# A change to a kernel

A Trainium2 kernel in raw Bass for eight cores. Each change is traced through the code before it is run; then its result is given, and at the end why.

## The inputs

From the reference program:

~~~python
D_MODEL = 2048
BATCH = 1
SEQ = 16384
DEPTH = 1
MIX_WIDTH = D_MODEL
A_HEAD_DIM = 128
A_WIDTH = MIX_WIDTH // 2
A_HEADS = A_WIDTH // A_HEAD_DIM
A_PATTERNS = ((128, 1), (512, 4), (2048, 16))
B_HEAD_DIM = 64
B_WIDTH = MIX_WIDTH - A_WIDTH
B_HEADS = B_WIDTH // B_HEAD_DIM
B_KV_HEADS = 2
B_GROUP = B_HEADS // B_KV_HEADS
B_KV_WIDTH = B_KV_HEADS * B_HEAD_DIM
B_WINDOW = 128
IN_WIDTH = 3 * A_WIDTH + B_WIDTH + 2 * B_KV_WIDTH
FF_MULTIPLE = 256
D_FF = ((8 * D_MODEL + 3 * FF_MULTIPLE - 1) // (3 * FF_MULTIPLE)) * FF_MULTIPLE
BLOCK = 128
ROPE_THETA = 10000.0
ALPHA = (2 * DEPTH) ** 0.25
BETA = (8 * DEPTH) ** -0.25
LN_EPS = 1e-5
RMS_EPS = 1e-6
kernel_name = "hymba_dilated_sinkswa_deepnorm_swiglu"
def setup_inputs(seed: int = 0) -> dict:
    key = jax.random.key(seed)
    ks = jax.random.split(key, 14)
    f32 = jnp.float32
    x = jax.random.normal(ks[0], (BATCH, SEQ, D_MODEL), f32)
    col_scale = jnp.asarray(np.concatenate([
        np.ones(2 * A_WIDTH, np.float32), np.full(A_WIDTH, BETA, np.float32),
        np.ones(B_WIDTH + B_KV_WIDTH, np.float32), np.full(B_KV_WIDTH, BETA, np.float32)]))
    w_in = jax.random.normal(ks[1], (DEPTH, D_MODEL, IN_WIDTH), f32) * (D_MODEL ** -0.5) * col_scale
    b_in = 0.02 * jax.random.normal(ks[2], (DEPTH, IN_WIDTH), f32)
    sinks = 0.5 * jax.random.normal(ks[3], (DEPTH, B_HEADS), f32)
    g_mix_a = 1.0 + 0.02 * jax.random.normal(ks[4], (DEPTH, A_WIDTH), f32)
    g_mix_b = 1.0 + 0.02 * jax.random.normal(ks[5], (DEPTH, B_WIDTH), f32)
    w_out = jax.random.normal(ks[6], (DEPTH, MIX_WIDTH, D_MODEL), f32) * (MIX_WIDTH ** -0.5) * BETA
    ln1_g = 1.0 + 0.02 * jax.random.normal(ks[7], (DEPTH, D_MODEL), f32)
    ln1_b = 0.02 * jax.random.normal(ks[8], (DEPTH, D_MODEL), f32)
    w_up = jax.random.normal(ks[9], (DEPTH, D_MODEL, 2 * D_FF), f32) * (D_MODEL ** -0.5) * BETA
    w_down = jax.random.normal(ks[10], (DEPTH, D_FF, D_MODEL), f32) * (D_FF ** -0.5) * BETA
    ln2_g = 1.0 + 0.02 * jax.random.normal(ks[11], (DEPTH, D_MODEL), f32)
    ln2_b = 0.02 * jax.random.normal(ks[12], (DEPTH, D_MODEL), f32)
    return {"x": x, "w_in": w_in, "b_in": b_in, "sinks": sinks, "g_mix_a": g_mix_a,
            "g_mix_b": g_mix_b, "w_out": w_out, "ln1_g": ln1_g, "ln1_b": ln1_b,
            "w_up": w_up, "w_down": w_down, "ln2_g": ln2_g, "ln2_b": ln2_b}
~~~

## The kernel

This version passes the check below. Parts that the changes do not touch are left out, as marked.

~~~python
import math
from contextlib import ExitStack
import numpy as np
import concourse.bass as bass
import concourse.mybir as mybir
from concourse.bass_utils import run_bass_kernel_spmd
F32 = mybir.dt.float32
BF16 = mybir.dt.bfloat16
AF = mybir.ActivationFunctionType
ALU = mybir.AluOpType
NCORES = 8
S = 16384
D = 2048
TOK = S // NCORES
KC = D // 128
DFF = 5632
FC = DFF // 128
# ... lines 18 to 21 left out
TS = 512
NT = TOK // TS
ROW = 1024
HALO = 66
class Prog:
# ... lines 27 to 29 left out
    def wait_ge(self, sem, value):
        if value > self.passed.get(sem, 0):
            self.passed[sem] = value
            self.eng.wait_ge(sem, value)
# ... lines 34 to 82 left out
    return si // 32, (si % 32) // 2, si % 2 == 0
SQ_B = [162, 165, 168, 171, 177, 178, 179, 180]
SQ_A = [184 + i // 2 for i in range(8)]
# ... lines 86 to 97 stand in the diff
    nc = bass.Bass("TRN2", target_bir_lowering=False)
    dt = nc.dram_tensor
    xT_d = dt("xT", [2, 4, 128, KC * 512], F32, kind="ExternalInput").ap()
# ... lines 101 to 112 left out
    wup_d = dt("wup", [FC, 128, KC * 256], F32, kind="ExternalInput").ap()
# ... lines 114 to 120 left out
    ys_d = dt("ys", [KC, 128, TOK], BF16, kind="Internal").ap()
    z_d = dt("zs", [KC, 128, 2 * TS], F32, kind="Internal").ap()
    x1s_d = dt("x1s", [KC, 128, TOK], F32, kind="Internal").ap()
    stack = ExitStack()
    with stack:
# ... lines 126 to 130 left out
        def sem(name):
            return stack.enter_context(nc.semaphore(name))
        def sems(name, n):
            return [sem("%s%d" % (name, i)) for i in range(n)]
        def at(o, n, dty):
            nel = n * (2 if dty == F32 else 1)
            assert o + nel <= ARENA_EL, (o, nel)
            v = arena[:, o:o + nel]
            return v.bitcast(F32) if dty == F32 else v
# ... lines 140 to 147 left out
        IDENT, PERMA, PERMB, ONES = (cst[:, i * 128:(i + 1) * 128] for i in range(4))
# ... lines 149 to 200 left out
        k1 = [take(17 * 128, BF16), at(o_bva, 17 * 128, BF16)]
        maskA = at(o_w + 2 * KC * 128, 12 * 512, BF16)
        qa = [at(h_base + i * 512, 512, BF16) for i in range(2)]
        psum = [[at(h_base + 1024 + (3 * i + j) * 512, 512, BF16) for j in range(3)] for i in range(2)]
        cur["o"] = h_base + FC * ROW
        o_xr = cur["o"]
        xr = ring(TS, F32, 4)
        o_r8 = cur["o"]
        sq = ring(TS, BF16, 2)
        zb = ring(TS, BF16, 2)
        rs = ring(TS, F32, 2)
        acc = [[at(o_r8 + (2 * h + i) * ROW, TS, F32) for i in range(2)] for h in range(2)]
        o_wk = cur["o"]
        wk = ring(TS, F32, 4)
        o_sg = cur["o"]
        sg = ring(TS, F32, 2)
        wk2 = wk + sg
# ... lines 218 to 229 stand in the diff
        sq1 = take(TS, F32)
        za = zr + [at(h_base + i * ROW, TS, F32) for i in range(4)]
        hrow = [at(h_base + (f + 12) % FC * ROW, 2 * TS, BF16) for f in range(FC)]
        yt_o = (h_base + 4 * ROW, o_w2)
        yt = [[at(o + c * TS, TS, BF16) for c in range(KC)] for o in yt_o]
        wo = [at(h_base + (12 + 2 * n) * ROW, KC * 128, BF16) for n in range(KC)]
        wv = [at(h_base + (20 + 4 * i) * ROW, KC * 256, BF16) for i in range(2)]
        o_z = o_x + 2 * KC * TS
        a11, a12, a21, a22 = (at(o_x + i * 4096, 4096, BF16) for i in range(4))
        s1, s2, s5 = (at(o_z + i * ROW, 4096, BF16) for i in (12, 8, 4))
        s6, s7 = a21, a12
        u1, u6 = (at(o_sg + i * ROW, 1024, BF16) for i in range(2))
        u3, u4, u7 = (at(o_xr + i * ROW, 1024, BF16) for i in range(3))
        c22 = [at(o_r8 + i * ROW, TS, F32) for i in range(2)]
        m2s, c11 = (at(o_r8 + i * ROW, TS, F32) for i in (2, 3))
        g21 = xr[3]
        zrow = [at(h_base + i * ROW, TS, F32) for i in range(12)]
        w_in, xh_in, xo_in = sems("w_in", 9), [sems("xh_in%d_" % t, 2) for t in range(4)], sems("xo_in", 4)
        ropeA_in, ropeB_in = sems("ropeA_in", 4), sems("ropeB_in", 4)
        cst_in, binb_in, bva_in, small_in = sem("cst_in"), sem("binb_in"), sem("bva_in"), sem("small_in")
        vx3_in, vrb_in, vww_in = sem("vx3_in"), sem("vrb_in"), sem("vww_in")
        maskA_in, maskB_in = sem("maskA_in"), sem("maskB_in")
        k0_out, v0_out, o_out = sems("k0_out", 4), sems("v0_out", 3), sems("o_out", 2)
        ysB_out, yro_out = sems("ysB_out", 2), sems("yro_out", 4)
        kT_in, v_in = sems("kT_in", 2), sems("v_in", 2)
        y_in, wo_in, xr_in = sems("y_in", 2), sems("wo_in", 4), sems("xr_in", 4)
        wk_out, wk_in, zd_out = sems("wk_out", 6), sems("wk_in", 4), sems("zd_out", 4)
        w2_in, wv_in, out_out = sems("w2_in", 3), sems("wv_in", 2), sem("out_out")
        acc_full, acc_act, acc_val = sem("acc_full"), sem("acc_act"), sem("acc_val")
        rot_full, rope_dve = sem("rot_full"), sem("rope_dve")
        vt_full, vt_copied, gmix_set, esink_set = sem("vt_full"), sem("vt_copied"), sem("gmix_set"), sem("esink_set")
        sb_full, sb_exp, sb_mask = sem("sb_full"), sem("sb_exp"), sem("sb_mask")
        ob_full, lb_sum, lb_inv, yb_set = sem("ob_full"), sem("lb_sum"), sem("lb_inv"), sem("yb_set")
        q_full, q_dve, k1_set = sem("q_full"), sem("q_dve"), sem("k1_set")
        sa_full, sa_exp, sa_mask, pv_full = sem("sa_full"), sem("sa_exp"), sem("sa_mask"), sem("pv_full")
        la_inv, ya_set = sem("la_inv"), sem("ya_set")
# ... lines 266 to 271 stand in the diff
        dn_full, r_set, zz_set, zsq_set, acc_set = (sem(n) for n in ("dn_full", "r_set", "zz_set", "zsq_set", "acc_set"))
        cast_set, tot_full, ln2_dve, ln2_act, ln2_pool, mc_set = (
            sem(n) for n in ("cast_set", "tot_full", "ln2_dve", "ln2_act", "ln2_pool", "mc_set"))
        pe, act, dve, pool, sp = Prog(nc.tensor), Prog(nc.scalar), Prog(nc.vector), Prog(nc.gpsimd), Prog(nc.sync)
        scale_a, scale_b = 1.0 / math.sqrt(128.0), 1.0 / math.sqrt(64.0)
        def x_cols(half, tt, kc, lo, hi):
            if half == 0:
                return xh[tt][kc // 8][:, (kc % 8) * 512 + lo:(kc % 8) * 512 + hi]
            return xo[tt][:, kc * 512 + lo:kc * 512 + hi]
# ... lines 281 to 284 left out
        def like(ap, dst):
            return ap if len(dst.shape) == 2 else ap.rearrange("p (a b) -> p a b", a=dst.shape[1])
# ... lines 287 to 335 left out
        def pe_tile(n):
# ... lines 337 to 346 left out
            if kind in VALUES:
                half, tt, s0 = int(kind == "v1"), b // 4, (b % 4) * 128
# ... lines 349 to 397 left out
        def pe_turn_v():
            pe.wait_ge(acc_act, ACT_NO[NO["vb", 0, 3]])
            for i in range(3):
                if i:
                    pe.wait_ge(vt_copied, i)
                for j in range(min(8, 17 - 8 * i)):
                    b = 8 * i + j - 1
                    src = vbh if b < 0 else vTB[:, 128 * b:128 * b + 128]
                    ins = nc.tensor.transpose(PT[:, j * 128:(j + 1) * 128], src, IDENT)
                ins.then_inc(vt_full, 1)
        def pe_score_b(si):
# ... lines 409 to 413 left out
            for e in range(2):
                s = 2 * si + e
                lo, hi = 64 * e, 64 * e + 64
# ... lines 417 to 491 left out
        def pe_sums_a(r):
# ... lines 493 to 497 left out
            for j in range(3):
                ins = nc.tensor.matmul(LA, ONES, psum[r % 2][j], start=(j == 0), stop=(j == 2))
            ins.then_inc(l_full, 1)
        def pe_square_sum(t, j):
# ... lines 502 to 509 left out
                pe.wait_ge(rt_set, 4 * t + 1)
            elif j == 0 and t == 0:
                pe.wait_ge(q_dve, 4 * 31 + 3)
            elif j == 0 and t == 1:
# ... lines 514 to 520 stand in the diff
        def stat_banks(i):
            return (banks[3], banks[4]) if i % 2 == 1 else (banks[5], banks[6])
# ... lines 523 to 529 stand in the diff
            elif n == 0 and t == 1:
# ... lines 531 to 538 stand in the diff
            return zrow[4 + n] if n < 8 else zrow[n - 8] if n < 12 else zr[n - 12]
        def up_block(g, b):
            p, f = g // FC, g % FC
            w = wv[f] if g < 2 else w2[f % 2]
            return w[:, b * 1024:(b + 1) * 1024]
        def pe_out_part(t, n, lo, hi, begins, ends):
            k = 16 * t + n
            pe.wait_ge(wo_in[n // 4], 64)
            pe.wait_ge(sc_set, 16 * t + (8 if lo == 8 else 16))
# ... lines 548 to 553 left out
            elif begins:
                pe.wait_ge(z_set, k - 2 if n else k)
            for kc in range(lo, hi):
                ins = nc.tensor.matmul(banks[n % 3], wo[n][:, kc * 128:(kc + 1) * 128], yt[t % 2][kc],
                                       start=(begins and kc == lo), stop=(ends and kc == hi - 1))
            if ends:
                ins.then_inc(o_full, 1)
        def pe_up(g, j):
            ba, bb, bc, bd = banks[0], banks[1], banks[2], banks[7]
            pb, w, x = ((ba, u1, s1), (bb, up_block(g, 0), s2), (bc, up_block(g, 3), s5), (bd, u6, s6), (ba, u7, s7),
                        (bb, u4, a22), (bc, u3, a11))[j]
            p = g // FC
            if j == 0:
# ... lines 567 to 570 left out
                else:
                    pe.wait_ge(xs_pool, 12)
                if f_of(g) == 0 and p == 0:
                    pe.wait_ge(z_set, 64)
# ... lines 575 to 600 left out
        def pe_totals(c):
            s0, s1 = stat_banks(c)
# ... lines 603 to 607 left out
            nc.tensor.matmul(s1, ONES, accb[1], start=True, stop=True).then_inc(tot_full, 1)
# ... lines 609 to 625 left out
        def pe_program():
# ... lines 627 to 673 left out
            for t in range(NT):
                for n in range(KC):
                    if t == 0 and n < 3:
# ... lines 677 to 684 stand in the diff
                                pe_square_sum(t + 1, 8 * (1 - g) + j)
            for f in range(FC):
# ... lines 687 to 693 stand in the diff
                for j in range(7):
                    pe_up(FC + f, j)
                    if f < 2 and j == 0:
# ... lines 697 to 705 left out
        def act_evict(n):
# ... lines 707 to 709 left out
            src = banks[bank_of(n)][:, 0:w]
            act.wait_ge(binb_in, 16)
            act.wait_ge(acc_full, n + 1)
            if kind in TURNED:
                r = TURN_NO[n] - 1
                dst = pre[r % 2][:, 0:w]
# ... lines 716 to 718 left out
            else:
                dst = vbh if kind == "vh" else by_block(vTB, b)
            nc.scalar.activation(out=dst, in_=like(src, dst), func=AF.Identity, bias=binb[:, ch:ch + 1],
# ... lines 722 to 745 left out
        def act_query_a(r):
# ... lines 747 to 749 left out
            nc.scalar.copy(out=qa[r % 2].rearrange("p (a m) -> p a m", a=4), in_=by4(qr[r % 3])).then_inc(qa_set, 1)
# ... lines 751 to 758 left out
        def act_square(t, j):
            c = CH_ORDER[j]
            if t == 0:
                dst = first_sq[j % 8]
                if j < 8:
                    act.wait_ge(y_in[0], 16)
                    act.wait_ge(q_full, 28)
                    act.wait_ge(q_dve, 4 * 31 if j >= 4 else 4 * 28)
                else:
# ... lines 768 to 776 stand in the diff
            act.wait_ge(ss_full, 16 * t + 8 * (2 - g))
            if t:
                act.wait_ge(sc_set, 16 * (t - 1) + 8 * (2 - g))
# ... lines 780 to 782 left out
                                 scale=1.0).then_inc(rt_set, 1)
            act.wait_ge(rt_set, e + 1)
            nc.scalar.activation(out=rs[g], in_=rs[g], func=AF.Exp, scale=-0.5).then_inc(rt_set, 1)
# ... lines 786 to 801 stand in the diff
            nc.scalar.activation(out=vr, in_=vr, func=AF.Exp, scale=-0.5).then_inc(fin_act, 1)
        def ln1_slot(t, n):
            k = 16 * t + n
# ... lines 805 to 807 left out
        def act_ln1(t, n):
# ... lines 809 to 813 left out
            nc.scalar.dma_start(out=x1s_d[n, :, t * TS:(t + 1) * TS], in_=wk2[s]).then_inc(wk_out[s], 16)
        def act_up_copy(g, i):
            src, dst = ((banks[0], c22[g % 2]), (banks[1], m2s), (banks[2], c11))[i]
            act.wait_ge(m_full, 7 * g + i + 1)
            if g == 0:
                act.wait_ge(st_full, 64)
# ... lines 820 to 828 left out
            nc.scalar.copy(out=dst, in_=src).then_inc(copy_set, 1)
        def act_silu(g, i):
            act.wait_ge(comb_set, 6 * g + 5)
            if i == 0:
                if g:
                    act.wait_ge(h_set, 2 * g)
                else:
                    act.wait_ge(z_set, 64)
# ... lines 837 to 839 left out
        def act_residual(j):
            n = (j // 2) if j < 32 else TAIL[j - 32][0]
            k = 64 + j
            act.wait_ge(xr_in[k % 4], 16 * (k // 4 + 1))
# ... lines 844 to 859 left out
        def act_sum_squares(p, j, n, h):
            z = zz_of(p, n, h)
            act.wait_ge(zz_set, j + 1)
            if n == 0:
                if p == 0:
                    act.wait_ge(st_full, 64)
# ... lines 866 to 868 left out
                nc.scalar.copy(out=acc[h][0], in_=z).then_inc(zsq_set, 1)
                nc.scalar.activation(out=acc[h][1], in_=z, func=AF.Square).then_inc(zsq_set, 1)
# ... lines 871 to 876 left out
            else:
                q = sq1
                act.wait_ge(fin_dve, 12)
                act.wait_ge(acc_set, acc_no(j - 1))
            nc.scalar.activation(out=q, in_=z, func=AF.Square).then_inc(zsq_set, 1)
        def act_ln2(m):
# ... lines 883 to 888 left out
            nc.scalar.dma_start(out=outT_d[n, :, t * TS:(t + 1) * TS], in_=z).then_inc(wk_out[m % 4], 16)
        def act_tail_copies(h):
            act.wait_ge(fin_act, 3 * (6 + h) + 3)
            act.wait_ge(dn_full, 62)
            for i in range(2):
                nc.scalar.copy(out=mc[h][i], in_=stat_banks(h)[i]).then_inc(mc_set, 1)
# ... lines 895 to 902 left out
        def act_program():
# ... lines 904 to 918 left out
            for u in range(200):
# ... lines 920 to 935 left out
                    if SQ_A[j] == u:
                        act_square(0, 8 + j)
                if u == ROOT_A:
# ... lines 939 to 947 stand in the diff
                                act_square(t + 1, 8 * (1 - g) + j)
                        if t + 1 < NT and ROOT_STEP[g] == n:
                            act_root(t + 1, g)
                    for i in range(KC):
                        if t and LN1_STEP[t - 1][i] == n:
                            act_ln1(t - 1, i)
            for f in range(FC):
                act_up_copy(f, 0)
                if f == 0:
                    act_finish(3, sq1)
# ... lines 958 to 963 left out
            for i in range(32):
# ... lines 965 to 967 left out
                nc.scalar.dma_start(out=z_d[n, :, h * TS:(h + 1) * TS], in_=zz_of(0, n, h)).then_inc(zd_out[i % 4], 16)
# ... lines 969 to 971 left out
            for f in range(FC):
                act_up_copy(FC + f, 0)
                if f < 2:
                    act_finish(4 + f, sq1)
# ... lines 976 to 1002 left out
        def dve_turn(n):
# ... lines 1004 to 1019 left out
            nc.vector.tensor_tensor(out=a_, in0=p_, in1=tab[:, 0:w], op=ALU.mult).then_inc(rope_dve, 1)
            dve.wait_ge(rot_full, r + 1)
            dve.wait_ge(rope_dve, 3 * r)
            nc.vector.tensor_tensor(out=b_, in0=q_, in1=tab[:, w:2 * w], op=ALU.mult).then_inc(rope_dve, 1)
# ... lines 1024 to 1029 left out
            dst = turned_to(n)
            dve.wait_ge(rope_dve, 3 * r + 2)
            nc.vector.tensor_tensor(out=dst, in0=like(a_, dst), in1=like(b_, dst), op=ALU.add).then_inc(rope_dve, 1)
        def dve_value(n):
            kind, g, m = TILES[n]
            c = 16 * g + m
            if kind == "v0":
                dst = spill_v[c % 12]
                dve.wait_ge(v0_out[c // 4 % 3], 64 * (c // 12))
            else:
                dst = spill_o[c % 8]
# ... lines 1041 to 1054 left out
        def dve_sums_b(b):
# ... lines 1056 to 1059 left out
            nc.vector.tensor_tensor(out=l_.rearrange("p (j q) -> p j q", j=4), in0=PB[6][:].rearrange("p (j q) -> p j q", j=4),
                                    in1=sink, op=ALU.add).then_inc(lb_sum, 1)
        def dve_finish_b(b):
# ... lines 1063 to 1065 left out
            nc.vector.tensor_tensor(out=yv, in0=PB[5][:].rearrange("p (a w) -> p a w", w=32),
                                    in1=l_.rearrange("p (a w) -> p a w", w=32), op=ALU.mult).then_inc(yb_set, 1)
        def dve_query(r, part):
# ... lines 1069 to 1072 left out
            if part == 0:
# ... lines 1074 to 1078 left out
                nc.vector.scalar_tensor_tensor(out=a_, in0=qb_, scalar=bias, in1=cs, op0=ALU.add,
                                               op1=ALU.mult).then_inc(q_dve, 1)
                nc.vector.scalar_tensor_tensor(out=b_[0:64, :], in0=qb_[64:128, :], scalar=bias[64:128], in1=sn[64:128, :],
                                               op0=ALU.add, op1=ALU.mult).then_inc(q_dve, 1)
            elif part == 1:
                nc.vector.scalar_tensor_tensor(out=b_[64:128, :], in0=qb_[0:64, :], scalar=bias[0:64], in1=sn[0:64, :],
                                               op0=ALU.add, op1=ALU.mult).then_inc(q_dve, 1)
# ... lines 1086 to 1092 left out
        def dve_turn_k(h, c):
# ... lines 1094 to 1098 left out
            src = kT[h % 2]
            if c == 0:
                nc.vector.tensor_copy(out=k1[h % 2][:, 0:128].rearrange("p (c i) -> p c i", c=4),
                                      in_=src[:, 0:TOK].rearrange("p (c w) -> p c w", c=4)[:, :, 480:512]).then_inc(k1_set, 1)
            nc.vector.tensor_copy(out=k1[h % 2][:, 128:].rearrange("p (b c i) -> p c b i", b=16, c=4)[:, c, :, :],
                                  in_=src[:, TOK + 512 * c:TOK + 512 * c + 512].rearrange("p (b i) -> p b i",
                                                                                          b=16)).then_inc(k1_set, 1)
        def dve_mask_a(u):
# ... lines 1107 to 1110 left out
            nc.vector.tensor_tensor(out=pba[i], in0=pba[i], in1=maskA[:, mi * 512:(mi + 1) * 512],
                                    op=ALU.mult).then_inc(sa_mask, 1)
        def dve_product(r):
            c = r - r // 4 - 1
            if r % 4 and c >= 4:
                dve.wait_ge(yro_out[c % 4], 16 * (c // 4))
            dve.wait_ge(la_inv, 2 * r + 2)
            nc.vector.tensor_tensor(out=y0_of(r), in0=OA[r % 2], in1=lsb[r % 2], op=ALU.mult).then_inc(ya_set, 1)
        def dve_square(j):
            c = CH_ORDER[j]
            if j < 8:
                dve.wait_ge(y_in[0], 16)
                dve.wait_ge(q_full, 28)
                dve.wait_ge(q_dve, 4 * 31 if j >= 4 else 4 * 28)
            else:
                dve.wait_ge(ya_set, 4 * c + 1)
                dve.wait_ge(ss_full, j - 7)
            nc.vector.tensor_tensor(out=first_sq[j % 8], in0=yt[0][c], in1=yt[0][c], op=ALU.mult).then_inc(sqd_set, 1)
        def dve_scale(t, i):
# ... lines 1130 to 1133 left out
            nc.vector.scalar_tensor_tensor(out=yt[t % 2][c], in0=yt[t % 2][c], scalar=gmix[:, c:c + 1], in1=rs[g],
                                           op0=ALU.mult, op1=ALU.mult).then_inc(sc_set, 1)
        def dve_out(k):
            dve.wait_ge(xr_in[k % 4], 16 * (k // 4 + 1))
# ... lines 1138 to 1150 stand in the diff
        def dve_ln1(t, n):
            k, (s, use) = 16 * t + n, ln1_slot(t, n)
            mu, vr = stat_banks(t)
            dve.wait_ge(wk_out[s], 16 * use)
            if k < 6:
                dve.wait_ge(ss_full, 16)
            dve.wait_ge(x_set, min(max(k - 5, 0), 32))
            dve.wait_ge(fin_act, 3 * t + 3)
            nc.vector.tensor_tensor(out=wk2[s], in0=z_of(t, n), in1=mu, op=ALU.subtract).then_inc(ln1_dve, 1)
            dve.wait_ge(ln1_dve, 2 * k + 1)
            nc.vector.tensor_tensor(out=wk2[s], in0=wk2[s], in1=vr, op=ALU.mult).then_inc(ln1_dve, 1)
        def dve_up(g, i):
            t_ = c22[g % 2]
            if i == 0:
                dve.wait_ge(copy_set, 3 * g + 3)
                nc.vector.tensor_tensor(out=m2s, in0=m2s, in1=c11, op=ALU.add).then_inc(comb_set, 1)
# ... lines 1167 to 1169 left out
            elif i == 2:
                dve.wait_ge(comb_set, 6 * g + 2)
                dve.wait_ge(m_full, 7 * g + 4)
                nc.vector.tensor_tensor(out=t_, in0=t_, in1=banks[7], op=ALU.add).then_inc(comb_set, 1)
# ... lines 1174 to 1176 left out
            elif i == 4:
                dve.wait_ge(comb_set, 6 * g + 4)
                dve.wait_ge(m_full, 7 * g + 6)
                nc.vector.tensor_tensor(out=c11, in0=c11, in1=banks[1], op=ALU.add).then_inc(comb_set, 1)
            else:
                dve.wait_ge(comb_set, 6 * g + 3)
                dve.wait_ge(m_full, 7 * g + 7)
                nc.vector.tensor_tensor(out=t_, in0=t_, in1=banks[2], op=ALU.add).then_inc(comb_set, 1)
        def dve_gate(g, i):
            f = f_of(g)
            if i == 0:
                dve.wait_ge(gate_set, 2 * g + 2)
                nc.vector.tensor_tensor(out=hrow[f][:, 0:TS], in0=banks[2], in1=c11, op=ALU.mult).then_inc(h_set, 1)
            else:
                dve.wait_ge(gate_set, 2 * g + 1)
                dve.wait_ge(comb_set, 6 * g + 6)
                nc.vector.tensor_tensor(out=hrow[f][:, TS:2 * TS], in0=c22[g % 2], in1=g21, op=ALU.mult).then_inc(h_set, 1)
        def dve_weights(g, i):
            b11, b12, b21, b22 = (up_block(g, b) for b in range(4))
            dst, x, y, op, product = ((u1, b11, b22, ALU.add, 1), (u6, b11, b12, ALU.add, 4), (u7, b21, b22, ALU.add, 5),
                                      (u4, b21, b11, ALU.subtract, 6), (u3, b12, b22, ALU.subtract, 7))[i]
            if g < 2:
                dve.wait_ge(wv_in[g], 16)
# ... lines 1200 to 1205 left out
            elif g == 0:
                dve.wait_ge(z_set, 64)
# ... lines 1208 to 1213 left out
            nc.vector.tensor_tensor(out=dst, in0=x, in1=y, op=op).then_inc(us_set, 1)
# ... lines 1215 to 1217 left out
        def dve_x_sum(p, i, q):
            dst, x, y, op = (v if e == 3 else v[:, q * 1024:(q + 1) * 1024] for e, v in enumerate(x_sum(i)))
# ... lines 1220 to 1249 left out
        def dve_cast(c):
# ... lines 1251 to 1257 left out
            if c == 3:
                dve.wait_ge(fin_dve, 14)
            for j in range(2):
                nc.vector.tensor_copy(out=accb[j], in_=acc[h][j]).then_inc(cast_set, 1)
        def dve_ln2(m):
            h, n = m // 16, m % 16
            mu, vr = stat_banks(h)
            z = wk[m % 4]
            dve.wait_ge(fin_act, 3 * (4 + h) + 3)
            dve.wait_ge(wk_in[m % 4], 16 * (8 + m // 4 + 1))
            nc.vector.tensor_tensor(out=z, in0=z, in1=mu, op=ALU.subtract).then_inc(ln2_dve, 1)
            dve.wait_ge(ln2_dve, 2 * m + 1)
            nc.vector.tensor_tensor(out=z, in0=z, in1=vr, op=ALU.mult).then_inc(ln2_dve, 1)
        def dve_tail(h, n):
            if n % 3 == 2:
                return
            mu, vr = stat_banks(h)
            z, k = zz_of(1, n, h), 64 + 2 * (11 * h + n - n // 3)
            dve.wait_ge(mc_set, 2 * h + 2)
            nc.vector.tensor_tensor(out=z, in0=z, in1=mu, op=ALU.subtract).then_inc(ln2_dve, 1)
            dve.wait_ge(ln2_dve, k + 1)
            nc.vector.tensor_tensor(out=z, in0=z, in1=vr, op=ALU.mult).then_inc(ln2_dve, 1)
        def dve_program():
            for n in range(HALO):
                if n and TILES[n - 1][0] in TURNED:
                    dve_turn(n - 1)
                if n == 48:
                    dve.wait_ge(small_in, 64)
                    nc.vector.tensor_scalar(out=gmix, in0=gmix, scalar1=32.0, scalar2=None, op0=ALU.mult).then_inc(gmix_set, 1)
# ... lines 1287 to 1309 left out
            for part in range(3):
                dve_query(0, part)
# ... lines 1312 to 1315 left out
            for u in range(200):
# ... lines 1317 to 1332 left out
                        dve_square(8 + j)
                for j in range(16):
                    if SCALE_0[j] == u:
# ... lines 1336 to 1344 stand in the diff
                        if t and LN1_STEP[t - 1][j] == n:
                            dve_ln1(t - 1, j)
                    for i in range(8):
                        if t == NT - 1 and XS_STEP[i] == n:
# ... lines 1349 to 1351 left out
            for g in range(FC):
                if g == 0:
                    dve_finish(3, sq1)
# ... lines 1355 to 1378 left out
            for g in range(FC, 2 * FC):
# ... lines 1380 to 1382 left out
                if g == FC + 1:
                    dve_finish(5, sq1)
# ... lines 1385 to 1398 left out
            for i, (n, h) in enumerate(TAIL):
                if i == 29:
                    dve_finish(6, tmp1)
# ... lines 1402 to 1413 left out
            dve_finish(7, tmp1)
            for m in range(16):
                dve_tail(1, m)
        def pool_w(ch, s):
            nc.gpsimd.dma_start(out=wsl[s], in_=win_d[ch]).then_inc(w_in[s], 16)
        def pool_y(t, lo, hi):
            dst = at(yt_o[t % 2] + lo * TS, (hi - lo) * TS, BF16).rearrange("p (c w) -> p c w", w=TS)
            nc.gpsimd.dma_start(out=dst, in_=ys_d[lo:hi, :, t * TS:(t + 1) * TS].rearrange("c p w -> p c w")).then_inc(y_in[t % 2], 16)
        def pool_xh(tt, i):
            nc.gpsimd.dma_start(out=xh[tt][i], in_=xT_d[0, tt, :, i * KC * 256:(i + 1) * KC * 256]).then_inc(xh_in[tt][i], 16)
        def pool_rope_a(half, tt):
            nc.gpsimd.dma_start(out=ropeA[tt], in_=ropeA_d[half, tt]).then_inc(ropeA_in[tt], 16)
        def pool_xo(tt):
            nc.gpsimd.dma_start(out=xo[tt], in_=xT_d[1, tt]).then_inc(xo_in[tt], 16)
        def pool_sums_a(r, j):
# ... lines 1429 to 1434 left out
            dst, two = psum[r % 2][(0, 2, 1)[j]], p6[:, 1024 * j:1024 * j + 1024]
            if j == 1:
                pair, dst = two.rearrange("p (t a m) -> p t a m", t=2, a=4), by4(dst)
            else:
                w = 128 if j == 0 else 32
# ... lines 1440 to 1454 stand in the diff
            pool_xh(0, 1)
            pool_w(9, 1)
            nc.gpsimd.dma_start(out=cst, in_=consts_d).then_inc(cst_in, 16)
# ... lines 1458 to 1519 left out
            for r in range(32):
# ... lines 1521 to 1526 left out
                if r == 6:
                    pool.wait_ge(q_full, 8)
                    pool_y(0, 8, 16)
# ... lines 1530 to 1533 left out
                if 28 <= r < 31:
# ... lines 1535 to 1538 left out
                    for n in range(4 * q, 4 * q + 4):
                        nc.gpsimd.dma_start(out=wo[n], in_=wout_d[n]).then_inc(wo_in[q], 16)
            pool.wait_ge(q_dve, 128)
            pool.wait_ge(sa_mask, 192)
# ... lines 1543 to 1563 stand in the diff
                    pool.wait_ge(m_full, 7 * k + 3)
                    pool.wait_ge(us_set, 5 * k + 5)
                elif 42 <= k < 44:
                    pool.wait_ge(m_full, 7 * k + 3)
                    pool.wait_ge(us_set, 5 * k + 5)
                elif 44 <= k < 60:
                    pool.wait_ge(dn_full, 2 * (k - 44) + 2)
# ... lines 1571 to 1574 left out
                if k < 42 or k >= 58:
                    f = k + 2 if k < 42 else k - 58
                    nc.gpsimd.dma_start(out=w2[k % 2][:, 0:2 * KC * 128], in_=wup_d[f]).then_inc(w2_in[k % 2], 16)
# ... lines 1578 to 1591 left out
            for h in range(2):
                pool.wait_ge(mc_set, 2 * h + 2)
                pool.wait_ge(acc_set, acc_no(32 + (28 if h == 0 else 31)))
                for n in range(2, KC, 3):
# ... lines 1596 to 1598 left out
                    nc.gpsimd.tensor_tensor(out=z, in0=z, in1=mc[h][1], op=ALU.mult).then_inc(ln2_pool, 1)
        def sp_residual(k):
# ... lines 1601 to 1605 left out
            elif k >= 4:
                sp.wait_ge(z_set, k - 3)
            if k < 64:
                src = xres_d[k % KC, :, k // KC * TS:(k // KC + 1) * TS]
            else:
# ... lines 1611 to 1613 left out
                src = x1s_d[n, :, t * TS:(t + 1) * TS]
            nc.sync.dma_start(out=xr[k % 4], in_=src).then_inc(xr_in[k % 4], 16)
# ... lines 1616 to 1624 left out
        def sp_values(h):
            if h >= 2:
                sp.wait_ge(pv_full, 24 * (h - 1))
            v3, src, done = vblk[h % 2].rearrange("p (b d) -> p b d", d=128), vn_d[h], v_in[h % 2]
            nc.sync.dma_start(out=v3[:, 17:33, :], in_=src[TOK:2 * TOK].rearrange("(b m) d -> m b d", m=128)).then_inc(done, 16)
            nc.sync.dma_start(out=v3[:, 33:37, :],
                              in_=src[0:TOK].rearrange("(k j m) d -> m k j d", k=4, j=4)[:, :, 3, :]).then_inc(done, 16)
            nc.sync.dma_start(out=v3[:, 37:69, :].rearrange("p (x a) d -> p x (a d)", a=4),
                              in_=src.rearrange("(x m a) d -> m x (a d)", m=128, a=4)).then_inc(done, 16)
            for c in range(4):
                nc.sync.dma_start(out=v3[32 * c:32 * c + 32, 0, :], in_=src[512 * c + 480:512 * c + 512, :]).then_inc(done, 16)
                nc.sync.dma_start(out=v3[32 * c:32 * c + 32, 1:17, :],
                                  in_=src[TOK + 512 * c:TOK + 512 * c + 512].rearrange("(b i) d -> i b d", i=32)).then_inc(done, 16)
# ... lines 1638 to 1645 left out
        def sp_store_values(n):
# ... lines 1647 to 1649 left out
            src = spill_o[c % 8] if half else spill_v[c % 12]
# ... lines 1651 to 1760 left out
def _masks(core):
# ... lines 1762 to 1771 left out
    first, second = [], []
# ... lines 1773 to 1856 left out
~~~

## The check

Each version is built for the chip and then run in the instruction-level simulator with its race detector on. The run must end, and the outputs must be finite and agree with the reference within bounds. A version can fail by a data race, a semaphore race, a deadlock, NaN or inf, wrong values, a read of memory that it has not written, or a refusal by the build. The simulator fills memory that was never written with NaN and refuses most reads of bytes that still belong to an earlier tile.

## Change 1, to the kernel above

~~~diff
--- before.py
+++ after.py
@@ -86,12 +86,12 @@
 SCALE_0 = [int(185.7 + i / 2) for i in range(16)]
 TOTALS_B, ROOT_B, ROOT_A = 183, 184, 188
 CH_ORDER = list(range(8, 16)) + list(range(8))
-SQ_STEP = {1: [1, 1, 2, 2, 3, 3, 4, 4], 0: [5, 5, 6, 6, 7, 7, 8, 8]}
-ROOT_STEP = {1: 5, 0: 9}
-SCALE_STEP = [int(6.0 + i * 8.5 / 16 + (0.2 if i < 8 else 0.4)) for i in range(16)]
+SQ_STEP = {1: [2, 2, 3, 3, 4, 4, 5, 5], 0: [6, 6, 7, 7, 8, 8, 9, 9]}
+ROOT_STEP = {1: 6, 0: 10}
+SCALE_STEP = [7 + i // 2 for i in range(8)] + [11 + i // 2 for i in range(8)]
 CUT = KC - 3
 TAIL = [(n, h) for n in range(CUT) for h in range(2)] + [(n, h) for h in range(2) for n in range(CUT, KC)]
-LN1_STEP = [[int(2.1 + i * per) for i in range(16)] for per in (14 / 16, 14 / 16, 12 / 16)]
+LN1_STEP = [[int(3.1 + i * per) for i in range(16)] for per in (0.8, 0.8, 0.72)]
 XS_STEP = [12, 12, 13, 14, 14, 14, 15, 15]
 XS_DOWN = [17 + i // 2 for i in range(20)]
 def build(debug=False):
@@ -218,12 +218,15 @@
         first_sq = [at(o_wk + i * TS, TS, BF16) for i in range(4)] + sq + zb
         o_ab = cur["o"]
         accb = ring(TS, BF16, 2)
-        rq = accb
+        rq = accb + [at(o_ab + 1024 + 10240 + i * TS, TS, BF16) for i in range(2)]
+        sq4 = sq + zb
         tmp1 = at(o_ab, TS, F32)
         o_w2 = cur["o"]
         w2 = ring(FC * 128, BF16, 2) + [at(o_wk, FC * 128, BF16)]
         mc = [[at(o_w2 + FC * 128 + (2 * h + i) * ROW, TS, F32) for i in range(2)] for h in range(2)]
         o_x = cur["o"]
+        zacc = at(o_x - 3072, TS, F32)
+        zcast = [at(o_x - 2048 + i * TS, TS, BF16) for i in range(2)]
         xt = [ring(TS, BF16, KC) for t in range(2)]
         zr = ring(TS, F32, KC)
         zx = [at(o_x + i * ROW, TS, F32) for i in range(KC)]
@@ -266,6 +269,7 @@
         qa_set, ps_set, l_full = sem("qa_set"), sem("ps_set"), sem("l_full")
         sqa_set, sqd_set, ss_full, rt_set, sc_set = (sem(n) for n in ("sqa_set", "sqd_set", "ss_full", "rt_set", "sc_set"))
         o_full, z_set, st_set, st_full = (sem(n) for n in ("o_full", "z_set", "st_set", "st_full"))
+        zs_set, zs_full = sem("zs_set"), sem("zs_full")
         fin_dve, fin_act, ln1_dve, x_set = (sem(n) for n in ("fin_dve", "fin_act", "ln1_dve", "x_set"))
         m_full, copy_set, comb_set, us_set = (sem(n) for n in ("m_full", "copy_set", "comb_set", "us_set"))
         xs_dve, xs_pool, gate_set, h_set = (sem(n) for n in ("xs_dve", "xs_pool", "gate_set", "h_set"))
@@ -514,7 +518,7 @@
                 pe.wait_ge(sa_exp, 192)
             elif j == 0:
                 pe.wait_ge(rt_set, 4 * (t - 1) + 3)
-            src = first_sq[j % 8] if t == 0 else rq[j % 2]
+            src = first_sq[j % 8] if t == 0 else rq[j % 4]
             nc.tensor.matmul(pb, ONES, src, start=(j % 8 == 0), stop=(j % 8 == 7)).then_inc(ss_full, 1)
         def f_of(g):
             return g % FC
@@ -523,7 +527,7 @@
         def pe_stats(k):
             t, n = k // KC, k % KC
             s0, s1 = stat_banks(t)
-            pe.wait_ge(st_set, 2 * (k + 1))
+            pe.wait_ge(st_set, k + 1)
             if n == 0 and t == 0:
                 pe.wait_ge(la_inv, 64)
                 pe.wait_ge(ya_set, 32)
@@ -531,8 +535,10 @@
                 pe.wait_ge(sa_exp, 192)
             elif n == 0:
                 pe.wait_ge(ln1_dve, 32 * (t - 1))
-            nc.tensor.matmul(s0, ONES, zb[k % 2], start=(n == 0), stop=(n == KC - 1))
-            nc.tensor.matmul(s1, ONES, sq[k % 2], start=(n == 0), stop=(n == KC - 1)).then_inc(st_full, 1)
+            nc.tensor.matmul(s1, ONES, sq4[k % 4], start=(n == 0), stop=(n == KC - 1)).then_inc(st_full, 1)
+        def pe_z_total(t):
+            pe.wait_ge(zs_set, 16 * (t + 1))
+            nc.tensor.matmul(stat_banks(t)[0], ONES, zcast[t % 2], start=True, stop=True).then_inc(zs_full, 1)
         def z_of(t, n):
             if t < NT - 1:
                 return za[(16 * t + n) % 20]
@@ -677,8 +683,10 @@
                         pe_out_part(t, n, 0, 8, False, True)
                     else:
                         pe_out_part(t, n, 0, KC, True, True)
-                    if t or n:
-                        pe_stats(16 * t + n - 1)
+                    if 16 * t + n >= 2:
+                        pe_stats(16 * t + n - 2)
+                    if t and n == 1:
+                        pe_z_total(t - 1)
                     for g in (1, 0):
                         for j in range(8):
                             if t + 1 < NT and SQ_STEP[g][j] == n - 1:
@@ -687,7 +695,9 @@
                 for j in range(7):
                     pe_up(f, j)
                     if f == 0 and j == 0:
+                        pe_stats(62)
                         pe_stats(63)
+                        pe_z_total(3)
             for i in range(32):
                 pe_down(0, i, i // 2, i % 2, 0, FC)
             for f in range(FC):
@@ -768,9 +778,9 @@
                     act.wait_ge(ya_set, 4 * c + 1)
                     act.wait_ge(ss_full, j - 7)
             else:
-                dst = rq[j % 2]
-                act.wait_ge(y_in[t % 2], 16 if t == 1 else 16 * (t // 2 + 1))
-                act.wait_ge(ss_full, 16 * t + j - 1)
+                dst = rq[j % 4]
+                act.wait_ge(y_in[t % 2], 16 * ((0, 1, 2, 3)[t] + (0 if j < 8 else 1)))
+                act.wait_ge(ss_full, max(16 * t + j - 3, 16))
             nc.scalar.activation(out=dst, in_=yt[t % 2][c], func=AF.Square).then_inc(sqa_set, 1)
         def act_root(t, g):
             e = 4 * t + 2 * (1 - g)
@@ -786,16 +796,18 @@
         def act_stats(k):
             z = z_of(k // KC, k % KC)
             act.wait_ge(z_set, k + 1)
-            if k < 2:
+            if k < 4:
                 act.wait_ge(ss_full, 16)
             else:
-                act.wait_ge(st_full, k - 1)
-            nc.scalar.copy(out=zb[k % 2], in_=z).then_inc(st_set, 1)
-            nc.scalar.activation(out=sq[k % 2], in_=z, func=AF.Square).then_inc(st_set, 1)
-        def act_finish(c, scratch):
+                act.wait_ge(st_full, k - 3)
+            nc.scalar.activation(out=sq4[k % 4], in_=z, func=AF.Square).then_inc(st_set, 1)
+        def act_finish(c, scratch, part=None):
             mu, vr = stat_banks(c)
-            act.wait_ge(fin_dve, 2 * c + 1)
-            nc.scalar.activation(out=scratch, in_=mu, func=AF.Square).then_inc(fin_act, 1)
+            if part != 1:
+                act.wait_ge(fin_dve, 2 * c + 1)
+                nc.scalar.activation(out=scratch, in_=mu, func=AF.Square).then_inc(fin_act, 1)
+            if part == 0:
+                return
             act.wait_ge(fin_dve, 2 * c + 2)
             nc.scalar.activation(out=vr, in_=vr, func=AF.Ln, bias=LN_EPS, scale=1.0).then_inc(fin_act, 1)
             act.wait_ge(fin_act, 3 * c + 2)
@@ -939,9 +951,9 @@
                     act_root(0, 0)
             for t in range(NT):
                 for n in range(KC):
-                    if t and n == 0:
-                        act_finish(t - 1, sq1)
                     act_stats(16 * t + n)
+                    if t and n in (1, 2):
+                        act_finish(t - 1, sq1, n - 1)
                     for g in (1, 0):
                         for j in range(8):
                             if t + 1 < NT and SQ_STEP[g][j] == n:
@@ -1138,13 +1150,18 @@
             dve.wait_ge(o_full, k + 1)
             nc.vector.scalar_tensor_tensor(out=z_of(k // KC, k % KC), in0=xr[k % 4], scalar=ALPHA, in1=banks[k % KC % 3], op0=ALU.mult,
                                            op1=ALU.add).then_inc(z_set, 1)
-        def dve_finish(c, scratch):
+        def dve_finish(c, scratch, part=None):
             mu, vr = stat_banks(c)
+            if part != 1:
+                if c < 4:
+                    dve.wait_ge(zs_full, c + 1)
+                else:
+                    dve.wait_ge(tot_full, c - 3)
+                nc.vector.tensor_scalar(out=mu, in0=mu, scalar1=1.0 / D, scalar2=None, op0=ALU.mult).then_inc(fin_dve, 1)
+            if part == 0:
+                return
             if c < 4:
                 dve.wait_ge(st_full, 16 * (c + 1))
-            else:
-                dve.wait_ge(tot_full, c - 3)
-            nc.vector.tensor_scalar(out=mu, in0=mu, scalar1=1.0 / D, scalar2=None, op0=ALU.mult).then_inc(fin_dve, 1)
             dve.wait_ge(fin_act, 3 * c + 1)
             nc.vector.scalar_tensor_tensor(out=vr, in0=vr, scalar=1.0 / D, in1=scratch, op0=ALU.mult,
                                            op1=ALU.subtract).then_inc(fin_dve, 1)
@@ -1336,9 +1353,9 @@
                         dve_scale(0, j)
             for t in range(NT):
                 for n in range(KC):
-                    if t and n == 0:
-                        dve_finish(t - 1, sq1)
                     dve_out(16 * t + n)
+                    if t and n in (1, 2):
+                        dve_finish(t - 1, sq1, n - 1)
                     for j in range(KC):
                         if t + 1 < NT and SCALE_STEP[j] == n:
                             dve_scale(t + 1, j)
@@ -1440,15 +1457,26 @@
                 pair, dst = two.rearrange("p (n t w) -> p t n w", t=2, w=w), dst.rearrange("p (n w) -> p n w", w=w)
             nc.gpsimd.tensor_tensor(out=dst, in0=pair[:, 0, :, :], in1=pair[:, 1, :, :], op=ALU.add).then_inc(ps_set, 1)
         WK_ALL = [16 * c for c in (22, 22, 21, 21)]
-        def pool_x_sums(i):
+        def pool_x_sum(i, q):
             dst, x, y, op = x_sum(i)
+            v = slice(q * 1024, (q + 1) * 1024)
             pool.wait_ge(x_set, 32)
             pool.wait_ge(ln1_dve, 64 if i == 0 else 72)
-            for q in range(4):
-                v = slice(q * 1024, (q + 1) * 1024)
-                if i == 2:
-                    pool.wait_ge(xs_pool, 4)
-                nc.gpsimd.tensor_tensor(out=dst[:, v], in0=x[:, v], in1=y[:, v], op=op).then_inc(xs_pool, 1)
+            if i == 2:
+                pool.wait_ge(xs_pool, 4)
+            nc.gpsimd.tensor_tensor(out=dst[:, v], in0=x[:, v], in1=y[:, v], op=op).then_inc(xs_pool, 1)
+        def pool_z_sum(t, n):
+            k = 16 * t + n
+            pool.wait_ge(z_set, k + 1)
+            if n == 1:
+                pool.wait_ge(zs_set, 16 * t)
+            else:
+                pool.wait_ge(zs_set, k - 1)
+            if n == 15 and t >= 2:
+                pool.wait_ge(zs_full, t - 1)
+            first = z_of(t, 0) if n == 1 else zacc
+            nc.gpsimd.tensor_tensor(out=zcast[t % 2] if n == 15 else zacc, in0=first, in1=z_of(t, n),
+                                    op=ALU.add).then_inc(zs_set, 2 if n == 15 else 1)
         def pool_program():
             pool_xh(0, 0)
             pool_w(8, 0)
@@ -1543,21 +1571,24 @@
             pool.wait_ge(sa_full, 192)
             for h in range(8):
                 pool.wait_ge(yro_out[3 * h % 4], 16 * (3 * h // 4 + 1))
-            pool_y(1, 0, 16)
+            pool_y(1, 8, 16)
+            pool_y(1, 0, 8)
             for n in range(12, 16):
                 nc.gpsimd.dma_start(out=wo[n], in_=wout_d[n]).then_inc(wo_in[3], 16)
-            for t in (2, 3):
-                for c in range(24):
-                    pool.wait_ge(yro_out[c % 4], 16 * (c // 4 + 1))
-                pool.wait_ge(o_full, 16 * (t - 1))
-                pool_y(t, 0, 16)
-            pool_x_sums(0)
-            pool_x_sums(1)
-            pool.wait_ge(o_full, 48 + 6)
-            nc.gpsimd.dma_start(out=wv[0], in_=wup_d[0]).then_inc(wv_in[0], 16)
-            pool_x_sums(2)
-            pool.wait_ge(o_full, 48 + 8)
-            nc.gpsimd.dma_start(out=wv[1], in_=wup_d[1]).then_inc(wv_in[1], 16)
+            for c in range(24):
+                pool.wait_ge(yro_out[c % 4], 16 * (c // 4 + 1))
+            for t in range(NT):
+                if t in (1, 2):
+                    pool.wait_ge(o_full, 16 * t)
+                    pool_y(t + 1, 8, 16)
+                    pool_y(t + 1, 0, 8)
+                for n in range(1, KC):
+                    pool_z_sum(t, n)
+                    if t == NT - 1 and n <= 12:
+                        pool_x_sum((n - 1) // 4, (n - 1) % 4)
+                    if t == NT - 1 and n in (6, 8):
+                        pool.wait_ge(o_full, 48 + n)
+                        nc.gpsimd.dma_start(out=wv[n // 2 - 3], in_=wup_d[n // 2 - 3]).then_inc(wv_in[n // 2 - 3], 16)
             pool.wait_ge(o_full, 64)
             for k in range(102):
                 if 2 <= k < 42:
~~~

### Trace

1. The diff, hunk by hunk.
 - Constants: the square, root, scale and LN1 steps move later.
 - Buffers: `rq` grows to four slots, `sq4 = sq + zb`, and `zacc` and `zcast` are placed below `o_x`.
 - Semaphores: `zs_set` and `zs_full` are new.
 - PE: `rq[j % 4]`; `pe_stats` makes only the square matmul and counts `k + 1`; `pe_z_total` writes `stat_banks(t)[0]`; stats run two tiles behind, with 62, 63 and the total at the end.
 - ACT: `act_square` has new `y_in` and `ss_full` waits; `act_stats` is a single square; `act_finish` splits in two.
 - DVE: `dve_finish` splits, and its halves go to n = 1 and 2.
 - Pool: `pool_x_sum` runs per quarter, `pool_z_sum` is new, each `pool_y(t)` becomes two DMAs, and the loop is interleaved.

2. Space of the new buffers. `w2` has two slots of 44·128 = 5632 at `o_w2`, so `o_x = o_w2 + 11264`. Then `zacc` is o_w2+8192..9216 (1024 elements), `zcast` is 9216..10240, and the extra `rq` is `o_ab+1024+10240` = o_w2+10240..11264. `yt[1]` at `o_w2` is 16·512 = 8192 long and ends at 8192. All four are disjoint and no space is added. Earlier owners of these bytes are not all printed.

3. Square ring. For t = 1, j = 4 writes `rq[0]`, last read by the matmul of j = 0, which brings `ss_full` to 17. The wait is max(16+4-3, 16) = 17. For j = 15 the wait is 28, the matmul of j = 11. This closes. In `act_stats`, k = 4 waits `st_full` 1, and k = 63 waits 60, the matmul of k = 59. The slots alias `first_sq[4..7]`, and `ss_full` 16 covers k < 4.

4. Pool sums. For t = 0: n = 1 waits 0, adds z0 and z1, count 1; n = 2 waits 1; n = 15 waits 14 and increments by 2, giving 16. For t = 1: n = 1 waits 16, and n = 2 (k = 18) waits 17. For t = 3: n = 15 waits 62 and reaches 64. `pe_z_total(t)` waits 16(t+1), which only the n = 15 sum completes. `zcast[t % 2]` is rewritten at t = 2 after `zs_full` 1 and at t = 3 after 2. The operands are SBUF only, legal for GpSimd. This closes.

5. Can the split finish lock up? In t = 1, PE does tile 17, then stats 15, then `pe_z_total(0)`. DVE does `dve_out(17)` first and then waits `zs_full` 1. Pool's sum of z15 needs only `z_set` 16. ACT squares tile 17 and then takes part 0; part 1 at n = 2 needs the DVE's second increment, which needs `st_full` 16 and `fin_act` 1. The order is acyclic. `dve_ln1` starts at int(3.1) = 3, after part 1.

6. Does Pool block the DVE in t = 3? `pool_x_sum` at n = 5 waits `ln1_dve` 72, that is four LN1 tiles of t = 2. `LN1_STEP[2][3]` = int(3.1+2.16) = 5, and the finish for t = 2 needs only `zs_set` 48, already made. No cycle is visible. The `x_set` producers are left out.

7. Is `za` rewritten under Pool? `dve_out(20)` reuses `za[0]`. LN1 of tile 0 is earlier on the DVE, at step 3 of t = 1, and its mean came from `zs_full` 1, hence after all sums of t = 0. Step 20 is n = 4 of t = 1, so this closes.

8. The split y loads. Before, `pool_y(1, 0, 16)` was one DMA and the reader waited for its full 16. Now `pool_y(1, 8, 16)` and `pool_y(1, 0, 8)` are issued back to back, and both do `.then_inc(y_in[t % 2], 16)`, here `y_in[1]`. The totals fit: t = 1 waits 16 then 32, t = 2 on `y_in[0]` (already 16) waits 32 then 48, and t = 3 waits 48 then 64.

9. Is 16 reachable only by the first DMA? `act_square(1, 0)` reads `yt[1][8]` after `y_in[1]` ≥ 16. No Pool wait stands between the two loads, so both are in flight. The DMA page of the Trainium skill says that each SDMA engine adds its own +1, that a queue does not order two DMAs, and that two in-flight DMAs on one semaphore let an early wait pass with increments of the later one; it asks for one semaphore per in-flight slot. Increments of the load of chunks 0..7 can therefore help meet the wait meant for chunks 8..15.

10. Does another wait cover it? The `ss_full` wait of max(16+0-3, 16) = 16 concerns the t = 0 squares. Nothing else in `act_square` refers to the load. The same pair recurs for t = 2 (wait 32) and t = 3 (wait 48). Two other printed users with several DMAs on one semaphore wait for the whole group: `wo_in[n // 4]` for 64, `small_in` for 64. `xh_in[tt][i]` uses one semaphore per half. Here the middle value is used, so the ambiguity stays open.

11. Later place: `w2[1]` loads 4096 elements at o_w2+5632..9728, over `zacc` and `zcast[0]`. The load follows `pool.wait_ge(o_full, 64)`. `zcast[0]` was last read by `pe_z_total(2)`, which PE issues in t = 3 at n = 1, before the tile that makes `o_full` 64. The last `zacc` read is Pool's own n = 15 sum, and no printed wait on `zs_set` 64 stands before the load. Lines 1571 to 1574 are left out, so this stays a possible second fault. `zcast[1]` starts at 9728 and is not touched by that load.

12. Weighing. Sums, rings and the split finish close. The `y_in` fault is met first, with t = 0 still running, is present in every schedule as two unordered groups of increments behind one intermediate wait, and precedes the possible `zacc` overwrite. Its data-race consequence comes through the same ambiguous wait. The forecast is a report of a semaphore race on `y_in[1]`; the remaining chance is that the simulator takes DMAs of one queue as completing in order.

Verdict before the run: it fails with a semaphore race (chance of passing: 17 in 100).

### Result

The version failed with a semaphore race.

~~~text
SemaphoreRace: Activation (I-19223) waits for semaphore $158 y_in1 >= 16, which can be met by Pool (I-27146) (incremented it to 16) and also by Pool (I-27147) (incremented it to 32): on hardware the wait may pass after either.
~~~

## Trying a fix

Steps 8 to 10 found it: I-19223 is `act_square(1, 0)` waiting for `y_in1` >= 16, I-27146 and I-27147 are the two loads of t = 1. Each half needs its own semaphore, for t = 2 and 3 too. Step 11's unguarded `zacc` reuse also gets its wait.

~~~diff
--- before.py
+++ after.py
@@ -256,5 +256,5 @@
         ysB_out, yro_out = sems("ysB_out", 2), sems("yro_out", 4)
         kT_in, v_in = sems("kT_in", 2), sems("v_in", 2)
-        y_in, wo_in, xr_in = sems("y_in", 2), sems("wo_in", 4), sems("xr_in", 4)
+        y_in, wo_in, xr_in = sems("y_in", 4), sems("wo_in", 4), sems("xr_in", 4)
         wk_out, wk_in, zd_out = sems("wk_out", 6), sems("wk_in", 4), sems("zd_out", 4)
         w2_in, wv_in, out_out = sems("w2_in", 3), sems("wv_in", 2), sem("out_out")
@@ -780,5 +780,8 @@
             else:
                 dst = rq[j % 4]
-                act.wait_ge(y_in[t % 2], 16 * ((0, 1, 2, 3)[t] + (0 if j < 8 else 1)))
+                if j < 8:
+                    act.wait_ge(y_in[t % 2], 16 * (t // 2 + 1))
+                else:
+                    act.wait_ge(y_in[2 + t % 2], 16 if t < 3 else 32)
                 act.wait_ge(ss_full, max(16 * t + j - 3, 16))
             nc.scalar.activation(out=dst, in_=yt[t % 2][c], func=AF.Square).then_inc(sqa_set, 1)
@@ -1436,5 +1439,6 @@
         def pool_y(t, lo, hi):
             dst = at(yt_o[t % 2] + lo * TS, (hi - lo) * TS, BF16).rearrange("p (c w) -> p c w", w=TS)
-            nc.gpsimd.dma_start(out=dst, in_=ys_d[lo:hi, :, t * TS:(t + 1) * TS].rearrange("c p w -> p c w")).then_inc(y_in[t % 2], 16)
+            done = y_in[t % 2 + (0 if lo == 8 else 2)]
+            nc.gpsimd.dma_start(out=dst, in_=ys_d[lo:hi, :, t * TS:(t + 1) * TS].rearrange("c p w -> p c w")).then_inc(done, 16)
         def pool_xh(tt, i):
             nc.gpsimd.dma_start(out=xh[tt][i], in_=xT_d[0, tt, :, i * KC * 256:(i + 1) * KC * 256]).then_inc(xh_in[tt][i], 16)
@@ -1591,4 +1595,5 @@
                         nc.gpsimd.dma_start(out=wv[n // 2 - 3], in_=wup_d[n // 2 - 3]).then_inc(wv_in[n // 2 - 3], 16)
             pool.wait_ge(o_full, 64)
+            pool.wait_ge(zs_set, 64)
             for k in range(102):
                 if 2 <= k < 42:
~~~

High halves count 16, 32 on `y_in[0]` (t = 0, 2) and on `y_in[1]` (t = 1, 3); low halves count 16 on `y_in[2]` and 16, 32 on `y_in[3]`. A later load on each follows the earlier square through `o_full`. `zs_set` ends at 64, so the Pool wait is met. Two more semaphores likely fit. The main risk is an earlier owner of the `zacc` or `rq` bytes in left-out lines. Chance of passing: 68 in 100.

The patched version failed with a data race.

~~~text
RaceCondition: Single-core race (core 0)
WRITE(arena) without proper synchronization with prior op READ(arena) that updates yro_out3 to 96, but this WRITE only waited on yro_out3 >= 80. The prior op is SDMA packets on HWDGE queue of SP (qSPDynamicHW) engines 0,1,2,3,4,5,6,7,8,9,10,11,12,13,14,15 (#258 on engine 0).
Prior Instruction I-28173 :  SP DMACopy out=[dt.bfloat16@ys_set+1836544:[[2048, 128], [1, 512]]] in=[dt.bfloat16@arena_set+71152:[[106400, 128], [1, 512]]] queue=qSPDynamicHW mode=Copy oob_is_err=True cce_op=AluOpType.bypass single_packet=False ant_dge_precooked=True  update:S[yro_out3]+=16
Current Instruction I-19228 : ACT Activation out=[dt.bfloat16@arena_set+71408:[[106400, 128], [1, 512]]] in=[dt.bfloat16@arena_set+66288:[[106400, 128], [1, 512]], 0, 1, 0] func=ActivationFunctionType.Square  update:S[sqa_set]++1
~~~

### A second try, on top of the first

The semaphore race is gone; the data race it hid now shows. I-19228 writes 71408..71920 from the chunk at 66288. Taking the write as `rq[2]` (`o_w2 + 10240`) puts `o_w2` at 61168 and the source at chunk 10: `act_square(1, 2)`. I-28173, the prior store, reads 71152..71664 and brings `yro_out3` to 96, the last of 24 stores (c = 23). The writer knew only 80, the count `dve_product` awaits for c = 23. The change's new `rq` slots set this off: the first eight stores that Pool awaited at h = 0..7 do not cover them. The square needs all last stores; their ring likely spans four 512-element slots, so ACT awaits 96 on each semaphore before j = 2. `zacc` and `zcast` already follow Pool's 24 waits.

~~~diff
--- before.py
+++ after.py
@@ -785,4 +785,7 @@
                     act.wait_ge(y_in[2 + t % 2], 16 if t < 3 else 32)
                 act.wait_ge(ss_full, max(16 * t + j - 3, 16))
+                if t == 1 and j == 2:
+                    for i in range(4):
+                        act.wait_ge(yro_out[i], 96)
             nc.scalar.activation(out=dst, in_=yt[t % 2][c], func=AF.Square).then_inc(sqa_set, 1)
         def act_root(t, g):
~~~

Stores c = 20..23 bring the four semaphores to 96, their final value, so the waits are exact and order every such store before `rq[2]` and `rq[3]` are first written; later squares follow on ACT. The stores likely precede the residual loads that ACT's progress feeds, so no cycle is expected. Another left-out owner of these bytes, or a later overlap not yet reached, remains the risk. Chance of passing: 72 in 100.

The patched version passed the check.

The run confirms that `y_in` and `yro_out` no longer race in the simulator; the patched version was not run on a chip. The patch cures both races and keeps the split loads. Only the wait on `yro_out[3]` is shown to be needed; the other three rest on a guessed ring, and the `zs_set` wait was not tested alone. Pool's h = 0..7 waits are not for "the first eight stores": `yro_out[3 * h % 4]` covers c = 0, 3, ..., 21.

## Why change 1 failed

The case turns on two rules. The Trainium skill's DMA page says that of two DMAs in flight on one semaphore, increments of the later can fill the wait meant for the earlier. Before the change each tile had one load, and the reader waited for its full count. That page measured stale data on trn2, so a chip could square chunks 8 to 15 before they land.

The second rule concerns reuse. A compute engine may write a buffer placed over the source of an SP DMA only after a wait that shows that the DMA has finished reading, here the wait for its full count. Before the change `rq` was only `accb`, outside these bytes, so the squares needed no wait for the last `yro_out` stores.

The trace in hindsight. Steps 8 to 10 decided it and hold: both DMAs on `y_in[1]`, no wait between, no other wait covering the read. Step 3, and step 12 after it, call the square ring closed from the `ss_full` waits alone, which is too strong: those order the reuse of a slot against earlier squares, not its first write against the earlier owner of its bytes. The second run showed that owner, an SP store whose read under `rq[2]` ACT did not know complete. Step 2 had rightly left the earlier owners open. Step 11's doubt about `w2[1]` over `zacc` is not settled by any run: the patched version adds `pool.wait_ge(zs_set, 64)` before that load, and no run reached it without the wait. `zcast[0]` was safe as that step says. Step 6 left the `x_set` producers open; the passing run reports no deadlock with them.

To carry over. When one DMA is split into two on the same semaphore and a reader waits for the first half's count, check that the second DMA is issued after a wait for the first one's full count or is ordered after the reader's wait, or give each half its own semaphore. When a ring grows into reused space, check the first write of each new slot against the earlier uses of those bytes, reads by DMA stores included.
